# A change to a kernel

A Trainium2 kernel in Tile for eight cores. Each change is traced through the code before it is run; then its result is given, and at the end why.

## The inputs

From the reference program:

~~~python
D_MODEL = 1024
BATCH = 1
SEQ = 512
DEPTH = 2
N_BRANCH = 4
HEAD_DIM = 64
BRANCH_WIDTH = D_MODEL // N_BRANCH
N_HEADS = BRANCH_WIDTH // HEAD_DIM
NORM_EPS = 1e-6
RW_DECAY_LORA = 64
RW_AAA_LORA = 64
RW_GATE_LORA = 128
RW_DECAY_SCALE = 0.606531
RW_LN_EPS = 64e-5
SB_BLOCK = 128
RET_CHUNK = 128
RET_GN_EPS = 1e-5
ROPE_BASE = 10000.0
CONV_WIDTH = 31
CONV_LN_EPS = 1e-5
D_FF = 2816
N_EXPERTS = 8
TOP_K = 2
D_FF_EXPERT = 1408
MOE_BLOCK = 256
RW_IN = 3 * BRANCH_WIDTH + RW_DECAY_LORA + RW_AAA_LORA + RW_GATE_LORA
SB_IN = 3 * BRANCH_WIDTH
RET_IN = 4 * BRANCH_WIDTH
CONV_IN = 2 * BRANCH_WIDTH
N_IN = RW_IN + SB_IN + RET_IN + CONV_IN
MIX_SPLITS = [RW_IN, RW_IN + SB_IN, RW_IN + SB_IN + RET_IN]
RW_SPLITS = [BRANCH_WIDTH, 2 * BRANCH_WIDTH, 3 * BRANCH_WIDTH,
             3 * BRANCH_WIDTH + RW_DECAY_LORA, 3 * BRANCH_WIDTH + RW_DECAY_LORA + RW_AAA_LORA]
kernel_name = "hybrid_rwkv7_stickbreak_retnet_conformer_moe"
~~~

The reference program's inputs, by name, type and shape, before any split over the cores:

~~~text
x: bfloat16 [1, 512, 1024]
norm_mix: bfloat16 [2, 1024]
w_in: bfloat16 [2, 1024, 3328]
rw_mu: bfloat16 [2, 1024]
rw_w0: bfloat16 [2, 256]
rw_w2: bfloat16 [2, 64, 256]
rw_a0: bfloat16 [2, 256]
rw_a2: bfloat16 [2, 64, 256]
rw_g2: bfloat16 [2, 128, 256]
rw_k_k: bfloat16 [2, 256]
rw_k_a: bfloat16 [2, 256]
rw_r_k: bfloat16 [2, 4, 64]
rw_ln_w: bfloat16 [2, 256]
rw_ln_b: bfloat16 [2, 256]
sb_q_norm: bfloat16 [2, 64]
sb_k_norm: bfloat16 [2, 64]
ret_gn: bfloat16 [2, 256]
conv_dw: bfloat16 [2, 31, 256]
conv_b: bfloat16 [2, 256]
conv_ln_w: bfloat16 [2, 256]
conv_ln_b: bfloat16 [2, 256]
w_gate: bfloat16 [2, 4, 1024, 1024]
w_branch: bfloat16 [2, 4, 256, 1024]
w_out: bfloat16 [2, 1024, 1024]
norm_ffn: bfloat16 [2, 1024]
ffn_w1: bfloat16 [1, 1024, 2816]
ffn_w3: bfloat16 [1, 1024, 2816]
ffn_w2: bfloat16 [1, 2816, 1024]
router: bfloat16 [1, 1024, 8]
moe_w1: bfloat16 [1, 8, 1024, 1408]
moe_w3: bfloat16 [1, 8, 1024, 1408]
moe_w2: bfloat16 [1, 8, 1408, 1024]
~~~

## The kernel

This version passes the check below. Parts that the changes do not touch are left out, as marked.

~~~python
import numpy as np
import ml_dtypes
from concourse import mybir
import concourse.bass as bass
BF = mybir.dt.bfloat16
F32 = mybir.dt.float32
AF = mybir.ActivationFunctionType
OP = mybir.AluOpType
ALL = ("core_a", "core_b", "hbm")
GROUPS = [list(range(8))]
S = 512
D = 1024
# ... lines 13 to 24 left out
def _consts():
# ... lines 26 to 53 left out
    for r in range(8):
# ... lines 55 to 61 left out
        kk = np.arange(S)
# ... lines 63 to 74 left out
    ol = np.zeros((8, 128, 8), np.float32)
    for r in range(8):
        ol[r, :, :r] = 1
    c["onel"] = ol
# ... lines 79 to 94 stand in the diff
        def ps(shape=(128, 512), dt=F32, tag="po"):
            return PS.tile(list(shape), dt, name="bank_" + tag, tag=tag)
        def pr(shape=(128, 512), dt=F32):
            return ps(shape, dt, "pr")
        loads = {}
        def load(pool, name, shape, dt, src, eng=None, tag=None):
            t_ = pool.tile(list(shape), dt, name=name, tag=tag or name, bufs=2 if tag == "wi" else 1)
            loads[name] = (eng or nc.sync).dma_start(out=t_[:], in_=src)
            return t_
        def cload(name, dt, per_core=False):
            src = cd[name]
# ... lines 106 to 114 left out
        identb = cload("ident", BF)
        pcol = {}
        for nm in ("norm_mix", "norm_ffn"):
            t_ = CP.tile([128, 2, 8], BF, name="pb_" + nm)
            for l in range(2):
                (nc.sync if nm == "norm_mix" and l == 0 else nc.gpsimd).dma_start(
                    out=t_[:, l], in_=ins[nm][l].rearrange("(j p) -> p j", p=128))
            f_ = CP.tile([128, 2, 8], F32, name="pf_" + nm)
# ... lines 123 to 139 stand in the diff
            wi = WP.tile([128, 8, 1152], BF, name="wi", tag="wi", bufs=2)
            cols = [(0, 0, 64), (64, 256, 64), (128, 512, 64), (192, 1280, 64), (576, 2048, 64), (704, 1792, 64),
                    (832, 1024, 64), (896, 2560, 64), (960, 1536, 64), (1024, 2304, 64)]
            for dst, so, n in cols[:3]:
                nc.sync.dma_start(out=wi[:, :, dst:dst + n], in_=src[:, :, bass.ds(h64 + so, n)])
            nc.sync.dma_start(out=wi[:, :, 256:512], in_=src[:, :, 768:1024])
# ... lines 146 to 152 left out
            wc = WP.tile([128, 8, 2, 4, 32], BF, name="wc")
# ... lines 154 to 156 left out
        def load_params():
            def col(name, src, n, L=2, off=0, dyn=None, dst=None):
                t_ = CP.tile([128, L], BF, name="pb_" + name)
                a = src if dyn is None else src[:, bass.ds(dyn + off, n)]
                nc.gpsimd.dma_start(out=t_[0:n, :], in_=a.rearrange("l c -> c l"))
                f_ = CP.tile([128, L], F32, name="pf_" + name)
                V.tensor_copy(f_[0:n, :], t_[0:n, :])
                pcol[name] = f_
            mu = ins["rw_mu"]
            t_ = CP.tile([128, 4, 2], BF, name="pb_mu")
# ... lines 167 to 173 left out
            V.tensor_copy(muf[:], t_[:])
            omu = CP.tile([128, 4, 2], F32, name="omu")
            V.tensor_scalar(omu[:], muf[:], -1.0, 1.0, op0=OP.mult, op1=OP.add)
            pcol["mu"], pcol["omu"] = muf, omu
            for nm in ("rw_w0", "rw_a0", "rw_k_k", "rw_k_a", "rw_ln_w", "rw_ln_b", "ret_gn"):
                col(nm, ins[nm], 64, dyn=h64g)
# ... lines 180 to 186 stand in the diff
            V.tensor_scalar(ka[:], pcol["rw_k_a"][0:64], -0.5, 1.0, op0=OP.mult, op1=OP.add)
# ... lines 188 to 198 stand in the diff
            for l in range(2):
                for s in range(4):
                    st = (30 - s) % 4
                    n = 8 if s < 3 else 7
                    src = ins["conv_dw"][l][st:31:4, bass.ds(pidg * 32, 32)]
                    nc.gpsimd.dma_start(out=dwb[32 * s:32 * s + 32, l, 8 - n:8], in_=src.rearrange("m c -> c m"))
# ... lines 205 to 207 left out
        wi, wc = load_win(0)
# ... lines 209 to 212 left out
            g2 = WP.tile([128, 64], BF, name="rg2")
# ... lines 214 to 228 left out
        sel4 = CP.tile([128, 32], F32, name="sel4")
        V.tensor_copy(sel4[:], identb[:, 0:32])
        for s in range(1, 4):
            V.tensor_tensor(sel4[:], sel4[:], identb[:, 32 * s:32 * s + 32], op=OP.add)
        def load_merge(l):
            wg = WP.tile([128, 4, 8, 128], BF, name="wg")
# ... lines 235 to 245 stand in the diff
        mergew = load_merge(0)
        oneh = cload("oneh", F32, True)
        onel = cload("onel", F32, True)
# ... lines 249 to 258 left out
        def allgather(dst, src):
            with tc.collective(replica_groups=GROUPS, shared_outs=[dst[:]], sems=1) as cc:
                (rv,) = cc.sems
                inc = cc.remote_dma_broadcast_einops(dst[:], src[:], remote_sem=rv, repeat="R p f -> S p R f")
                cc.wait_inc(rv, inc, acquire=[dst[:]])
        def alltoall(dst, src):
            with tc.collective(replica_groups=GROUPS, shared_outs=[dst[:]], sems=1) as cc:
# ... lines 266 to 274 stand in the diff
        hT = hTp[:, :, 2:S + 2]
        zero1 = CP.tile([128, 1], F32, name="zero1")
        V.memset(zero1[:], 0.0)
        def first_norm():
            ss = P.tile([128, 4], F32, name="ss0")
            rs = P.tile([128, 4], F32, name="rs0")
# ... lines 281 to 288 stand in the diff
            for j in range(8):
                p_ = ps((128, 512), BF)
                for b in range(4):
                    T.transpose(p_[:, 128 * b:128 * b + 128], xs[:, b, 128 * j:128 * j + 128], identb[:])
                if j % 2:
                    A.activation(hT[:, j], p_[:], AF.Copy, scale=pcol["norm_mix"][:, 0, j:j + 1])
                else:
                    V.tensor_scalar(hT[:, j], p_[:], pcol["norm_mix"][:, 0, j:j + 1], None, op0=OP.mult)
            p_ = ps((128, 512), BF)
            xo = P.tile([128, 4, 128], BF, name="xo", tag="send")
            V.tensor_copy(xo[:], xt[:, :, bass.ds(pidv * 128, 128)])
# ... lines 300 to 330 stand in the diff
            pc = lambda n, p=64: pcol[n][0:p, l:l + 1]
            f4 = lambda a: a.rearrange("p c t -> p (c t)")
# ... lines 333 to 351 stand in the diff
                for j in range(8):
                    T.matmul(p_[0:m], lhsT=wi[:, j, c0:c0 + m], rhs=hT[:, j], start=(j == 0), stop=(j == 7))
                return p_
# ... lines 355 to 361 stand in the diff
                A.activation(e[0:n], p_[0:n, 2:258], AF.Copy, scale=pcol["omu"][0:n, idx, l:l + 1])
                V.scalar_tensor_tensor(o[0:n], p_[0:n, 1:257], pcol["mu"][0:n, idx, l:l + 1], e[0:n], op0=OP.mult, op1=OP.add)
                return o
            rk = shifted(projh(0), 128, 0, t256("rk", p=128))
            wa = shifted(projh(256), 128, 2, t256("wa", p=128))
            pqg = projq(832)
            psk = proj(192, 64)
            gg = shifted(projh(384), 128, 3, t256("gg", p=128))
            vv = shifted(projh(128, 64), 64, 1, P.tile([64, 256], BF, name="vv"))
            r_ = rk[0:64]
            k_ = t256("k_")
# ... lines 373 to 397 stand in the diff
                V.tensor_copy(tw2[:], wa[64:128])
                pz = pr()
                T.matmul(pz[0:64, 0:256], lhsT=w2t[0:64], rhs=tw[0:64], start=True, stop=True)
                T.matmul(pz[0:64, 256:512], lhsT=a2t[0:64], rhs=tw2[:], start=True, stop=True)
                lw = t256("lw")
                A.activation(lw[:], pz[0:64, 0:256], AF.Tanh, scale=0.5, bias=pc("rw_w0"))
                ta = t256("ta")
                A.activation(ta[:], pz[0:64, 256:512], AF.Tanh, scale=0.5, bias=pc("rw_a0"))
# ... lines 406 to 413 stand in the diff
                A.activation(Pi[:], L_[:], AF.Exp, scale=-1.0)
                Pp = t256("Pp")
                V.tensor_tensor(Pp[:], L_[:], lw[:], op=OP.subtract)
                A.activation(Pp[:], Pp[:], AF.Exp)
                km = t256("km")
                V.tensor_scalar(km[:], ta[:], pc("rw_k_a"), pc("omka"), op0=OP.mult, op1=OP.add)
# ... lines 420 to 434 left out
                mtx = P.tile([128, 4096], BF, name="mtx", tag="big2")
                MT = mtx[:, 0:1024].rearrange("p (c q t) -> p c q t", c=2, q=4)
                xm = mtx[:, 1024:2048].rearrange("p (q c t) -> p q c t", q=4, c=2)
                tok = mtx[:, 2048:2560].rearrange("p (c q t) -> p c q t", c=2, q=4)
# ... lines 439 to 442 left out
                for q in range(1):
                    V.tensor_tensor(xm[:, q], pX[:], invm[:, q].unsqueeze(1).to_broadcast([128, 2, 128]), op=OP.mult)
                for c in range(2):
                    cs = slice(128 * c, 128 * c + 128)
                    p_ = pr()
                    arc = ar[:, c].rearrange("p a t -> p (a t)")
# ... lines 449 to 454 stand in the diff
                X, Xt = xm[:, 0], xt16
                Ti, Tti = b2("Ti0"), b2("Tti0")
                V.tensor_tensor(f4(Ti[:]), f4(X), id4[:], op=OP.add)
                V.tensor_tensor(f4(Tti[:]), f4(Xt[:]), id4[:], op=OP.add)
                ptA = pr((128, 2, 4, 64), BF)
# ... lines 460 to 468 left out
                for q in range(3):
# ... lines 470 to 475 left out
                    if q < 2:
                        A.activation(Xn[:], pn[:], AF.Copy)
                        A.activation(Xtn[:], pnt[:], AF.Copy)
                        X, Xt = Xn, Xtn
# ... lines 480 to 510 left out
                gh = b2("gh")
# ... lines 512 to 531 left out
                allgather(sg, se)
                pe = pr((128, 2, 128))
                for c in range(2):
# ... lines 535 to 547 stand in the diff
                gate = t256("gate", BF)
                A.activation(gate[:], pbg[0:64, 256:512], AF.Copy)
                s0 = P.tile([64, 64], BF, name="s0")
                V.tensor_scalar(s0[:], sg[:, bass.ds((pidv // 2) * 2, 1), :].rearrange("p o k -> p (o k)"), flag[:], None, op0=OP.mult)
                psC = pr((128, 64))
# ... lines 553 to 569 stand in the diff
                om = mix[:, 0:1536].bitcast(F32)
                at = mix[:, 1536:2304]
                for q, (o, n, co) in enumerate(((0, 256, 0), (256, 512, 257))):
                    p_ = ps()
                    T.matmul(p_[:, 0:n], lhsT=qs[:, 128 * q:128 * q + 128], rhs=ks[:, 0:n], start=True, stop=False)
                    T.matmul(p_[:, 0:n], lhsT=identb[:], rhs=sbneg[:, o:o + n], start=False, stop=True)
# ... lines 576 to 580 left out
                rq2 = t256("rq2", p=128)
                V.tensor_tensor(rq2[:], prq[:, 0:256], rotq[:], op=OP.mult)
                rq = t256("rq", BF)
                V.tensor_tensor(rq[:], rq2[0:64], rq2[64:128], op=OP.add)
                prk = proj(576)
                rk2 = ring("sf", "rk2", [128, S])
# ... lines 587 to 614 stand in the diff
                        T.matmul(pvt[:, b], lhsT=hT[:, j, 128 * b:128 * b + 128], rhs=wi[:, j, 960:1088], start=(j == 0), stop=(j == 7))
                vt = mix[:, 3072:3584].rearrange("p (b c) -> p b c", b=4)
                A.activation(vt, pvt[:], AF.Copy)
                ptt = ps((128, 6, 128), BF)
                for j in range(6):
                    T.transpose(ptt[:, j], at[:, 128 * j:128 * j + 128], identb[:])
# ... lines 621 to 627 left out
                qoff = [0, 0, 128, 128]
                coff = [0, 256, 512, 640]
                qn = [256, 256, 128, 128]
                rs_ = mix[:, 2304:3072]
                for js, o, n in (((0, 1), 0, 512), ((2, 3), 512, 256)):
                    p_ = ps()
# ... lines 634 to 702 stand in the diff
            for i in range(4):
                p_ = ps()
                pv_ = p_[:].rearrange("p (k b i) -> p b k i", k=4, b=2)
                for h in range(4):
                    if i == 0:
                        T.matmul(p_[:].rearrange("p (b t) -> p b t", b=2), lhsT=wb[0:64, 0, h],
                                 rhs=rb[0:64, 2 * h:2 * h + 2, 0:256], start=(h == 0), stop=(h == 3))
                    elif i < 3:
                        base, c0 = ((64, 0), (0, 256))[i - 1]
# ... lines 712 to 722 left out
            G.tensor_tensor(mg[2][:], mg[2][:], mg[3][:], op=OP.add)
            mb = ring("b1", "mb", [128, S], BF)
            V.tensor_tensor(mb[:], mg[0][:], mg[2][:], op=OP.add)
            rm = P.tile([128, 8, S], BF, name="rm", tag="big0")
            allgather(rm, mb)
            p_ = ps()
# ... lines 729 to 739 stand in the diff
            hid = P.tile([128, nt, S], BF, name="hid", tag="hid")
            for f in range(nt):
                m = min(128, nf - 128 * f)
                p1, p3 = ps(), ps()
                for j in range(8):
                    T.matmul(p1[0:m], lhsT=w1[:, j, 128 * f:128 * f + m], rhs=hT[:, j], start=(j == 0), stop=(j == 7))
                for j in range(8):
                    T.matmul(p3[0:m], lhsT=w3[:, j, 128 * f:128 * f + m], rhs=hT[:, j], start=(j == 0), stop=(j == 7))
                th = ring("sf", "fth", [128, S])
# ... lines 749 to 761 left out
            rx = P.tile([128, 8, S], BF, name="rx", tag="big2")
            alltoall(rx, sx)
            p_ = ps()
            for r in range(8):
                T.matmul(p_[:], lhsT=identb[:], rhs=rx[:, r], start=(r == 0), stop=(r == 7))
            V.scalar_tensor_tensor(xown[:], p_[:], 0.5, xown[:], op0=OP.mult, op1=OP.add)
# ... lines 768 to 775 stand in the diff
                    T.matmul(pl[:, b], lhsT=xg[:, j, 128 * b:128 * b + 128], rhs=rt2[:, j], start=(j == 0), stop=(j == 7))
            for b in range(4):
# ... lines 778 to 785 stand in the diff
            lgl, lg, mx, le, ge = t48("lgl"), t48("lg"), t48("mx"), t48("le"), t48("ge")
            V.tensor_copy(lgl[:], pl[:, :, 8:16])
            V.tensor_tensor(lg[:], pl[:, :, 0:8], lgl[:], op=OP.add)
            V.tensor_tensor(le[:], lg[:], oneh[:].unsqueeze(1).to_broadcast([128, 4, 8]), op=OP.mult)
            lo = t4("lo")
# ... lines 791 to 801 left out
            for b in range(1, 4):
                T.matmul(pp[:, b:4], lhsT=onesb[:], rhs=selb[:, 0:4 - b], start=False, stop=(b == 3))
            for b in range(4):
                T.matmul(pp[:, 4:5], lhsT=onesb[:], rhs=selb[:, b:b + 1], start=(b == 0), stop=(b == 3))
            pos = t4("pos")
            V.scalar_tensor_tensor(pos[:], pp[:, 0:4], 1.0, sel[:], op0=OP.add, op1=OP.mult)
# ... lines 808 to 816 stand in the diff
            V.scalar_tensor_tensor(gt_[:], lo[:], 2.0, mx[:, :, 0], op0=OP.mult, op1=OP.subtract)
            V.tensor_tensor(gt_[:], gt_[:], mx[:, :, 1], op=OP.subtract)
            V.tensor_tensor(gt_[:], gt_[:], rs[:], op=OP.mult)
            A.activation(gt_[:], gt_[:], AF.Tanh, scale=0.5)
            V.tensor_scalar(gt_[:], gt_[:], 0.25, 0.25, op0=OP.mult, op1=OP.add)
            sx = P.tile([128, 8, S], BF, name="sx", tag="big0")
            gain = pcol["norm_ffn"]
            def experts(s0, n, first):
# ... lines 825 to 850 left out
                for t0, m in ms:
# ... lines 852 to 854 left out
                    g_ = ring("b1", "pgt", [128, S], BF)
                    V.tensor_copy(g_[0:m], p_[0:m])
                    pgt.append(g_)
                for f in range(nt):
# ... lines 859 to 862 left out
                    th = ring("sf", "mth", [128, n])
# ... lines 864 to 887 left out
            for s0 in range(CAP, S, CAP):
                with tc.If(rc > s0):
                    experts(s0, min(CAP, S - s0), False)
            rx = P.tile([128, 8, S], BF, name="rx", tag="big2")
            alltoall(rx, sx)
            p_ = ps()
            for r in range(8):
# ... lines 895 to 904 stand in the diff
        norm_from(send_x(), pcol["norm_ffn"][:, 0])
        ffn(fw1, fw3, fw2, 352)
        xg = send_x()
        mw1 = load(WP, "mw1", [128, 8, 1408], BF, ins["moe_w1"][0, 0].rearrange("(j p) c -> p j c", p=128))
        mw3 = load(WP, "mw3", [128, 8, 1408], BF, ins["moe_w3"][0, 0].rearrange("(j p) c -> p j c", p=128))
# ... lines 910 to 912 left out
        V.tensor_tensor(rtf[:], rt[:], pcol["norm_ffn"][:, 1].unsqueeze(2).to_broadcast([128, 8, 8]), op=OP.mult)
        V.tensor_copy(rt2[:, :, 0:8], rtf[:])
        V.tensor_tensor(rt2[:, :, 8:16], rtf[:], rt2[:, :, 0:8], op=OP.subtract)
        lastn = norm_from(xg, pcol["norm_mix"][:, 1])
        tc.add_manual_dep(loads["mw1"].ins, lastn.ins.name, mybir.DependencyInfo(mybir.DependencyClass.Sync, mybir.DependencyReason.DATA), reason="after the exchange")
# ... lines 918 to 924 stand in the diff
            for j in range(8):
                T.transpose(p_[:, 128 * j:128 * j + 128], xf[:, j, 128 * b:128 * b + 128], identb[:])
            if b % 2:
                A.activation(ot[:, b], p_[:], AF.Copy)
# ... lines 929 to 931 left out
~~~

## The check

Each version is built for the chip and then run in the instruction-level simulator with its race detector on. The run must end, and the outputs must be finite and agree with the reference within bounds. A version can fail by a data race, a semaphore race, a deadlock, NaN or inf, wrong values, a read of memory that it has not written, or a refusal by the build. The simulator fills memory that was never written with NaN and refuses most reads of bytes that still belong to an earlier tile. Tile gives a tile its slot at its first write; tiles of one tag take their slots in the order in which the code first writes them, while other ready work may be reordered; a deadlock over slots is found when the kernel is built.

## Change 1, to the kernel above

~~~diff
--- before.py
+++ after.py
@@ -79,16 +79,17 @@
     c["ltri"] = lt.astype(bf)
     c["iota"] = np.tile(np.arange(192, dtype=np.float32), (128, 1)).astype(bf)
     return c
-def kernel(tc, ins, outs, dbg=None):
+def kernel(tc, ins, outs):
     nc = tc.nc
     V, A, G, T = nc.vector, nc.scalar, nc.gpsimd, nc.tensor
     pid = nc.sync.partition_id()
     pidv = nc.vector.partition_id()
     h64 = (pid // 2) * 64
-    b64 = (pidv % 2) * 64
     pidg = nc.gpsimd.partition_id()
     h64g = (pidg // 2) * 64
-    b256 = (pidv % 2) * 256
+    pidt = nc.tensor.partition_id()
+    o64 = (pidt % 2) * 64
+    o256 = (pidt % 2) * 256
     cd = {k: nc.inline_tensor(v, name="cst_" + k) for k, v in _consts().items()}
     with tc.sbuf_pool(name="cst", bufs=1) as CP, tc.sbuf_pool(name="wt", bufs=1) as WP, \
             tc.sbuf_pool(name="act", bufs=1) as P, tc.psum_pool(name="ps", bufs=4) as PS:
@@ -123,17 +124,12 @@
             for l in range(2):
                 V.tensor_copy(f_[:, l], t_[:, l])
             pcol[nm] = f_
-        onesf = CP.tile([128, 128], F32, name="onesf")
+        onesf = CP.tile([128, 1], F32, name="onesf")
         V.memset(onesf[:], 1.0)
-        nhalf = CP.tile([128, 4], F32, name="nhalf")
+        nhalf = CP.tile([128, 8], F32, name="nhalf")
         V.memset(nhalf[:], -0.5)
         onesb = CP.tile([128, 128], BF, name="onesb")
         V.memset(onesb[:], 1.0)
-        epsc = {}
-        for nm, v in (("n6", 1e-6), ("rw", 64e-5), ("n5", 1e-5), ("one", 1.0), ("l12", 0.5 * float(np.log(1e12)))):
-            e = CP.tile([128, 1], F32, name="eps_" + nm)
-            V.memset(e[:], v)
-            epsc[nm] = e
         w_in = ins["w_in"]
         def load_win(l):
             src = w_in[l].rearrange("(j p) c -> p j c", p=128)
@@ -180,7 +176,9 @@
             col("rw_r_k", ins["rw_r_k"].rearrange("l h c -> l (h c)"), 64, dyn=h64g)
             col("sb_q_norm", ins["sb_q_norm"], 64)
             col("sb_k_norm", ins["sb_k_norm"], 64)
-            col("conv_b", ins["conv_b"], 32, dyn=pidg * 32)
+            cvb = CP.tile([1, 2, 32], BF, name="cvb")
+            nc.gpsimd.dma_start(out=cvb[:], in_=ins["conv_b"][:, bass.ds(pidg * 32, 32)].unsqueeze(0))
+            pcol["conv_b"] = cvb
             for nm in ("rw_w0", "rw_a0"):
                 V.tensor_scalar(pcol[nm][0:64], pcol[nm][0:64], 0.5, None, op0=OP.mult)
             ka = CP.tile([64, 2], F32, name="omka")
@@ -188,11 +186,11 @@
             V.tensor_scalar(pcol["rw_k_a"][0:64], pcol["rw_k_a"][0:64], 0.5, None, op0=OP.mult)
             pcol["omka"] = ka
             for nm in ("conv_ln_w", "conv_ln_b"):
-                t_ = CP.tile([32, 2, 8], BF, name="pb_" + nm)
+                t_ = CP.tile([64, 2, 4], BF, name="pb_" + nm)
                 for l in range(2):
-                    nc.gpsimd.dma_start(out=t_[:, l], in_=ins[nm][l].rearrange("(j p) -> p j", p=32))
-                f_ = CP.tile([32, 2, 8], F32, name="pf_" + nm)
-                V.tensor_copy(f_[:], t_[:])
+                    nc.gpsimd.dma_start(out=t_[:, l], in_=ins[nm][l].rearrange("(j p) -> p j", p=64))
+                f_ = CP.tile([64, 2, 4], F32, name="pf_" + nm)
+                V.tensor_scalar(f_[:], t_[:], 0.5, None, op0=OP.mult)
                 pcol[nm] = f_
             dwb = CP.tile([128, 2, 8], BF, name="dwb")
             V.memset(dwb[:], 0.0)
@@ -235,11 +233,8 @@
             for i in range(4):
                 nc.sync.dma_start(out=wg[:, i], in_=ins["w_gate"][l, i].rearrange("(j p) c -> p j c", p=128))
             wb = WP.tile([128, 4, 4, 128], BF, name="wb")
-            for i, base in ((0, 0), (1, 64), (2, 0)):
+            for i, base in ((0, 0), (1, 64), (2, 0), (3, 64)):
                 nc.sync.dma_start(out=wb[base:base + 64, i], in_=ins["w_branch"][l, i].rearrange("(h p) c -> p h c", p=64))
-            for g in range(2):
-                nc.sync.dma_start(out=wb[64 + 32 * g:96 + 32 * g, 3],
-                                  in_=ins["w_branch"][l, 3, 128 * g:128 * g + 128, :].rearrange("(j p) c -> p j c", p=32))
             wo = WP.tile([128, 8, 128], BF, name="wo")
             nc.sync.dma_start(out=wo[:], in_=ins["w_out"][l].rearrange("(j p) c -> p j c", p=128))
             return wg, wb, wo
@@ -266,9 +261,19 @@
                 (rv,) = cc.sems
                 inc = cc.remote_dma_broadcast_einops(dst[:], src[:], remote_sem=rv, rearrange="R p S f -> S p R f")
                 cc.wait_inc(rv, inc, acquire=[dst[:]])
-        def rsqrt_ps(out, pst, scale, eps_ap, tmp):
-            A.activation(tmp, pst, AF.Ln, scale=scale, bias=eps_ap)
-            A.activation(out, tmp, AF.Exp, scale=-0.5)
+        def rsqrt_cols(src, n, nm):
+            r = P.tile([128, n], F32, name=nm)
+            hi = P.tile([128, n], BF, name=nm + "h")
+            lo = P.tile([128, n], BF, name=nm + "l")
+            G.tensor_tensor(r[:], src, nhalf[:, 0:n], op=OP.pow)
+            V.tensor_copy(hi[:], r[:])
+            V.tensor_tensor(lo[:], r[:], hi[:], op=OP.subtract)
+            return hi, lo
+        def bcast(out, parts, i0, n, m):
+            for i in range(n):
+                for k, r in enumerate(parts):
+                    T.matmul(out[:, 128 * i:128 * i + 128], lhsT=r[:, i0 + i:i0 + i + 1].to_broadcast([128, m]), rhs=identb[:],
+                             start=(k == 0), stop=(k == len(parts) - 1))
         xown = P.tile([128, S], F32, name="xown")
         hTp = P.tile([128, 8, S + 2], BF, name="hTp")
         V.memset(hTp[:, :, 0:2], 0.0)
@@ -281,8 +286,8 @@
             junk = P.tile([128, D], BF, name="junk", tag="big1")
             for b in range(4):
                 A.activation(junk[:], xt[:, b], AF.Square, accum_out=ss[:, b:b + 1])
-            A.activation(rs[:], ss[:], AF.Ln, scale=1.0 / D, bias=epsc["n6"][:])
-            A.activation(rs[:], rs[:], AF.Exp, scale=-0.5)
+            V.tensor_scalar(rs[:], ss[:], 1.0 / D, 1e-6, op0=OP.mult, op1=OP.add)
+            G.tensor_tensor(rs[:], rs[:], nhalf[:, 0:4], op=OP.pow)
             xs = P.tile([128, 4, D], BF, name="xs", tag="big2")
             for b in range(4):
                 V.tensor_scalar(xs[:, b], xt[:, b], rs[:, b:b + 1], None, op0=OP.mult)
@@ -300,31 +305,32 @@
             for b in range(4):
                 T.transpose(p_[:, 128 * b:128 * b + 128], xo[:, b], identb[:])
             V.tensor_copy(xown[:], p_[:])
+        def row_rs(xg, nm):
+            ss = P.tile([128, 4], F32, name=nm + "s")
+            V.reduce_sum(ss[:], xg[:, :, S:S + 8].rearrange("p r (k b) -> p b r k", k=2), axis=mybir.AxisListType.XY)
+            V.tensor_scalar(ss[:], ss[:], 1.0 / D, 1e-6, op0=OP.mult, op1=OP.add)
+            rs = P.tile([128, 4], F32, name=nm)
+            G.tensor_tensor(rs[:], ss[:], nhalf[:, 0:4], op=OP.pow)
+            return rs
         def norm_from(xg, gain):
-            sq = P.tile([128, 8, S], BF, name="sq", tag="big1")
+            rs = row_rs(xg, "nrs")
+            rsb = P.tile([128, 4], BF, name="nrsb")
+            V.tensor_copy(rsb[:], rs[:])
             xs = P.tile([128, 8, S], BF, name="xg2", tag="big2")
-            pss = ps()
             for j in range(8):
-                if j % 2:
-                    V.tensor_tensor(sq[:, j], xg[:, j], xg[:, j], op=OP.mult)
-                else:
-                    A.activation(sq[:, j], xg[:, j], AF.Square)
-                T.matmul(pss[:], lhsT=onesb[:], rhs=sq[:, j], start=(j == 0), stop=(j == 7))
-                V.tensor_scalar(xs[:, j], xg[:, j], gain[:, j:j + 1], None, op0=OP.mult)
-            lnt = ring("sf", "lnt", [128, S])
-            table_b()
+                V.tensor_scalar(xs[:, j], xg[:, j, 0:S], gain[:, j:j + 1], None, op0=OP.mult)
+            pb = pr()
+            bcast(pb, (rsb,), 0, 4, 128)
             rr = ring("b1", "rr", [128, S], BF)
-            rsqrt_ps(rr[:], pss[:], 1.0 / D, epsc["n6"][:], lnt[:])
+            A.activation(rr[:], pb[:], AF.Copy)
             for j in range(8):
                 last = V.tensor_tensor(hT[:, j], xs[:, j], rr[:], op=OP.mult)
             return last
-        RB = {"rf": 10, "sf": 5, "b1": 6, "rb": 12}
+        RB = {"rf": 10, "sf": 4, "b1": 6, "rb": 12}
         def ring(tag, name, shape, dt=F32):
             return P.tile(list(shape), dt, name=name, tag=tag, bufs=RB[tag])
         def t256(name, dt=F32, p=64, n=256):
             return ring("rf" if dt == F32 else "rb", name, [p, n], dt)
-        def table_b():
-            A.preload_act_table_set("natural_log_exp_and_others")
         def layer(l):
             w2t, a2t, g2t = lora
             wg, wb, wo = mergew
@@ -333,19 +339,27 @@
             v2 = lambda t_: t_.rearrange("p (c t) -> p c t", c=2)
             send = P.tile([128, S], BF, name="send", tag="send")
             mix = P.tile([128, 5632], BF, name="mix", tag="hid")
-            hx = P.tile([128, 8, 516], BF, name="hx", tag="big1")
-            hh = hx[:, :, 0:258]
-            hq = hx[:, :, 258:514]
-            for g in range(2):
-                V.tensor_copy(hh[:, 4 * g:4 * g + 4], hTp[:, 4 * g:4 * g + 4, bass.ds(b256, 258)])
-            for g in range(2):
-                for j in range(4 * g, 4 * g + 4):
-                    V.tensor_copy(hq[:, j].rearrange("p (k i) -> p k i", k=4),
-                                  hT[:, j].rearrange("p (k i) -> p k i", k=4)[:, :, bass.ds(b64, 64)])
+            def groupnorm(src, eps, nm, pool):
+                st = P.tile([128, 2, 6], F32, name=nm + "st")
+                mv = P.tile([128, 2, 2], F32, name=nm + "mv")
+                rs = P.tile([128, 2], F32, name=nm + "rs")
+                for c in range(2):
+                    V.bn_stats(st[:, c], src[:, c])
+                for c in range(2):
+                    V.bn_aggr(mv[:, c], st[:, c])
+                V.tensor_scalar(rs[:], mv[:, :, 1], eps, None, op0=OP.add)
+                G.tensor_tensor(rs[:], rs[:], nhalf[:, 0:2], op=OP.pow)
+                yn = ring("rb", nm, [128, 2, 64], BF)
+                for c in range(2):
+                    V.tensor_scalar(yn[:, c], src[:, c], mv[:, c, 0:1], rs[:, c:c + 1], op0=OP.subtract, op1=OP.mult)
+                pT = pool((128, 256), BF)
+                for c in range(2):
+                    T.transpose(pT[0:64, 128 * c:128 * c + 128], yn[:, c], identb[:])
+                return pT
             def projh(c0, m=128):
                 p_ = pr()
                 for j in range(8):
-                    T.matmul(p_[0:m, 0:258], lhsT=wi[:, j, c0:c0 + m], rhs=hh[:, j], start=(j == 0), stop=(j == 7))
+                    T.matmul(p_[0:m, 0:258], lhsT=wi[:, j, c0:c0 + m], rhs=hTp[:, j, bass.ds(o256, 258)], start=(j == 0), stop=(j == 7))
                 return p_
             def proj(c0, m=128):
                 p_ = ps()
@@ -355,7 +369,8 @@
             def projq(c0):
                 p_ = ps()
                 for j in range(8):
-                    T.matmul(p_[:, 0:256], lhsT=wi[:, j, c0:c0 + 128], rhs=hq[:, j], start=(j == 0), stop=(j == 7))
+                    T.matmul(p_[:, 0:256].rearrange("p (k i) -> p k i", k=4), lhsT=wi[:, j, c0:c0 + 128],
+                             rhs=hT[:, j].rearrange("p (k i) -> p k i", k=4)[:, :, bass.ds(o64, 64)], start=(j == 0), stop=(j == 7))
                 return p_
             def shifted(p_, n, idx, o):
                 e = t256("sh", p=128)
@@ -373,25 +388,26 @@
             V.tensor_copy(k_[:], rk[64:128])
             kk0 = t256("kk0")
             V.tensor_scalar(kk0[:], k_[:], pc("rw_k_k"), None, op0=OP.mult)
-            nsq = ring("sf", "nsq", [64, 512])
-            A.activation(nsq[:, 256:512], kk0[:], AF.Square)
-            A.activation(nsq[:, 0:256], pqg[0:64, 0:256], AF.Square)
-            ksq = ring("sf", "ksq", [64, 512])
-            A.activation(ksq[:], psk[0:64], AF.Square)
-            pn1 = pr()
-            T.matmul(pn1[0:64], lhsT=onesf[0:64, 0:64], rhs=nsq[:], start=True, stop=True)
-            pn2 = pr()
-            T.matmul(pn2[0:64], lhsT=onesf[0:64, 0:64], rhs=ksq[:], start=True, stop=True)
-            nrm = ring("sf", "nrm", [128, 512])
-            V.tensor_scalar(nrm[0:64, 0:256], pn1[0:64, 0:256], 1.0 / 64, 1e-6, op0=OP.mult, op1=OP.add)
-            V.tensor_scalar(nrm[0:64, 256:512], pn1[0:64, 256:512], 1e-24, 1e12, op0=OP.max, op1=OP.mult)
-            V.tensor_scalar(nrm[64:128], pn2[0:64], 1.0 / 64, 1e-6, op0=OP.mult, op1=OP.add)
-            A.activation(nrm[:], nrm[:], AF.Ln)
-            last_b = A.activation(nrm[:], nrm[:], AF.Exp, scale=-0.5)
+            ksq0 = t256("ksq0")
+            A.activation(ksq0[:], kk0[:], AF.Square)
+            pn1 = pr((128, 8))
+            for c in range(2):
+                T.matmul(pn1[:, c:c + 1], lhsT=ksq0[:, 128 * c:128 * c + 128], rhs=onesf[0:64, 0:1], start=True, stop=True)
+            ss1 = P.tile([128, 2], F32, name="ss1")
+            V.tensor_scalar(ss1[:], pn1[:, 0:2], 1e-24, None, op0=OP.max)
+            rkk1 = rsqrt_cols(ss1[:], 2, "rs1")
             sbx = P.tile([128, 2048], F32, name="sbx", tag="big0")
             qs = sbx[0:64, 0:256]
             ks = sbx[0:64, 256:768]
-            with tc.issue_after(last_b.ins):
+            qsq = sbx[0:64, 1540:1796]
+            rgt = P.tile([64, 256], BF, name="rgt")
+            A.activation(qsq, pqg[0:64, 0:256], AF.Square)
+            ksq = ring("sf", "ksq", [64, 512])
+            A.activation(ksq[:], psk[0:64], AF.Square)
+            A.activation(qs, pqg[0:64, 0:256], AF.Copy, scale=pc("sb_q_norm"))
+            A.activation(rgt[:], pqg[64:128, 0:256], AF.Copy)
+            V.tensor_scalar(ks, psk[0:64], pc("sb_k_norm"), None, op0=OP.mult)
+            if True:
                 tw = t256("tw", BF)
                 tw2 = t256("tw2", BF)
                 A.activation(tw[0:64], wa[0:64], AF.Tanh)
@@ -406,8 +422,10 @@
                 V.tensor_scalar(lw[:], lw[:], -0.5 * 0.606531, -0.5 * 0.606531, op0=OP.mult, op1=OP.add)
                 L_ = t256("L_")
                 V.tensor_tensor_scan(L_[:], scanm[:], lw[:], 0.0, op0=OP.mult, op1=OP.add)
+                pkb = pr()
+                bcast(pkb[0:64], rkk1, 0, 2, 64)
                 kk = t256("kk")
-                V.scalar_tensor_tensor(kk[:], kk0[:], 1e6, nrm[0:64, 256:512], op0=OP.mult, op1=OP.mult)
+                V.tensor_tensor(kk[:], kk0[:], pkb[0:64, 0:256], op=OP.mult)
                 Pc = t256("Pc")
                 A.activation(Pc[:], L_[:], AF.Exp)
                 Pi = t256("Pi")
@@ -449,6 +467,31 @@
                     T.matmul(p_[:, 0:256], lhsT=be[:, cs], rhs=arc, start=True, stop=True)
                     T.matmul(p_[:, 256:512], lhsT=ke[:, cs], rhs=arc, start=True, stop=True)
                     V.tensor_tensor(MT[:, c].rearrange("p a t -> p (a t)"), p_[:], mask4[:], op=OP.mult)
+                pa_, pb_ = ps(), ps()
+                for k, p_ in ((1, pb_), (0, pa_)):
+                    for j in range(8):
+                        T.matmul(p_[:], lhsT=wc[:, j, k].rearrange("p s c -> p (s c)"), rhs=hT[:, j], start=(j == 0), stop=(j == 7))
+                th = ring("b1", "cth", [128, S], BF)
+                A.activation(th[:], pb_[:], AF.Tanh, scale=0.5)
+                u0 = ring("b1", "u0", [128, S], BF)
+                V.scalar_tensor_tensor(u0[:], th[:], 1.0, pa_[:], op0=OP.add, op1=OP.mult)
+                u4 = P.tile([128, 32 + S], BF, name="u4")
+                G.memset(u4[:], 0.0)
+                for s in range(4):
+                    G.tensor_copy(u4[32 * s:32 * s + 32, 32 + s:32 + S], u0[32 * s:32 * s + 32, 0:S - s])
+                dwl = P.tile([128, 8, 32], BF, name="dwl")
+                for m in range(8):
+                    G.tensor_scalar(dwl[:, m], sel4[:], pcol["dw"][:, l, 7 - m:8 - m], None, op0=OP.mult)
+                pcv = ps((128, 8, 32))
+                for s in range(8):
+                    for m in range(8):
+                        o = 32 - 4 * m + 64 * s
+                        T.matmul(pcv[0:64, s], lhsT=u4[:, o:o + 64], rhs=dwl[:, m], start=(m == 0), stop=False)
+                    T.matmul(pcv[0:64, s], lhsT=onesb[0:1, 0:64], rhs=pcol["conv_b"][:, l], start=False, stop=True)
+                cu = P.tile([64, 8, 32], BF, name="cu")
+                A.activation(cu[:], pcv[0:64], AF.Copy)
+                cr = P.tile([64, 8, 32], BF, name="cr")
+                alltoall(cr, cu)
                 b2 = lambda nm: ring("rb", nm, [128, 2, 128], BF)
                 xt16 = b2("xt16")
                 V.tensor_tensor(xt16[:], MT[:, :, 0], v2(bd16[:]), op=OP.mult)
@@ -535,13 +578,13 @@
                     T.matmul(pe[0:64, c], lhsT=gh[:, c, 0:64], rhs=MT[:, c, 1], start=True, stop=True)
                 E = P.tile([64, 2, 128], BF, name="E")
                 V.tensor_tensor(E[:], pe[0:64], ar[:, :, 1], op=OP.add)
-                rkk = t256("rkk")
+                rkk = t256("rkk", BF)
                 V.scalar_tensor_tensor(rkk[:], r_, pc("rw_r_k"), kp[:], op0=OP.mult, op1=OP.mult)
                 tg = t256("tg", BF, p=128)
                 A.activation(tg[:], gg[:], AF.Tanh, scale=0.5)
                 V.tensor_scalar(tg[:], tg[:], 0.5, 0.5, op0=OP.mult, op1=OP.add)
                 pbg = pr()
-                T.matmul(pbg[0:64, 0:256], lhsT=onesf[0:64, 0:64], rhs=rkk[:], start=True, stop=True)
+                T.matmul(pbg[0:64, 0:256], lhsT=onesb[0:64, 0:64], rhs=rkk[:], start=True, stop=True)
                 T.matmul(pbg[0:64, 256:512], lhsT=g2t[:], rhs=tg[:], start=True, stop=True)
                 bon = t256("bon")
                 V.tensor_tensor(bon[:], pbg[0:64, 0:256], vb, op=OP.mult)
@@ -553,17 +596,51 @@
                 T.matmul(psC[0:64], lhsT=phi[:, 0], rhs=s0[:], start=True, stop=True)
                 s1 = P.tile([64, 64], BF, name="s1")
                 V.scalar_tensor_tensor(s1[:], psC[0:64], pend[:, 0:1], st1f[:], op0=OP.mult, op1=OP.add)
-                py = pr((128, 2, 128))
-                for c in range(2):
-                    T.matmul(py[0:64, c], lhsT=tok[:, c, 1], rhs=MT[:, c, 3], start=True, stop=False)
-                    T.matmul(py[0:64, c], lhsT=gh[:, c, 64:128], rhs=MT[:, c, 1], start=False, stop=False)
-                    T.matmul(py[0:64, c], lhsT=(s0, s1)[c][:], rhs=E[:, c], start=False, stop=True)
-                yr = mtx[0:64, 2560:3584].bitcast(F32)
-                ylast = A.activation(yr[:, 0:256], f4(py[0:64]), AF.Copy)
-                V.scalar_tensor_tensor(qs, pqg[0:64, 0:256], pc("sb_q_norm"), nrm[0:64, 0:256], op0=OP.mult, op1=OP.mult)
-                V.scalar_tensor_tensor(ks, psk[0:64], pc("sb_k_norm"), nrm[64:128], op0=OP.mult, op1=OP.mult)
-                rgt = t256("rgt")
-                V.tensor_copy(rgt[:], pqg[64:128, 0:256])
+                py = pr((128, 2, 64))
+                for c in range(2):
+                    T.matmul(py[:, c], lhsT=MT[:, c, 3], rhs=tok[:, c, 1], start=True, stop=False)
+                    T.matmul(py[:, c], lhsT=MT[:, c, 1], rhs=gh[:, c, 64:128], start=False, stop=False)
+                    T.matmul(py[:, c], lhsT=E[:, c], rhs=(s0, s1)[c][:], start=False, stop=True)
+                bg = t256("bg")
+                V.scalar_tensor_tensor(bg[:], bon[:], pc("rw_ln_b"), gate[:], op0=OP.add, op1=OP.mult)
+                glw = t256("glw")
+                V.tensor_scalar(glw[:], gate[:], pc("rw_ln_w"), None, op0=OP.mult)
+                pyT = groupnorm(py, 64e-5, "gy", pr)
+                V.tensor_tensor(glw[:], pyT[0:64, 0:256], glw[:], op=OP.mult)
+                V.tensor_tensor(send[0:64, 0:256], glw[:], bg[:], op=OP.add)
+                cst = P.tile([64, 6], F32, name="cst")
+                cmv = P.tile([64, 2], F32, name="cmv")
+                crf = cr[:].rearrange("p r c -> p (r c)")
+                V.bn_stats(cst[:], crf)
+                V.bn_aggr(cmv[:], cst[:])
+                crs = P.tile([64, 1], F32, name="crs")
+                V.tensor_scalar(crs[:], cmv[:, 1:2], 1e-5, None, op0=OP.add)
+                G.tensor_tensor(crs[:], crs[:], nhalf[0:64, 0:1], op=OP.pow)
+                cn = t256("cn", BF)
+                V.tensor_scalar(cn[:], crf, cmv[:, 0:1], crs[:], op0=OP.subtract, op1=OP.mult)
+                pct = ps((128, 4, 64), BF)
+                for q in range(4):
+                    T.transpose(pct[0:64, q], cn[:, 64 * q:64 * q + 64], identb[0:64, 0:64])
+                ch = ring("rf", "ch", [64, 4, 64])
+                V.tensor_tensor(ch[:], pct[0:64], pcol["conv_ln_w"][:, l].unsqueeze(2).to_broadcast([64, 4, 64]), op=OP.mult)
+                V.tensor_tensor(ch[:], ch[:], pcol["conv_ln_b"][:, l].unsqueeze(2).to_broadcast([64, 4, 64]), op=OP.add)
+                cth = ring("rf", "cth2", [64, 4, 64])
+                A.activation(cth[:], ch[:], AF.Tanh)
+                V.scalar_tensor_tensor(send[64:128, 256:512].rearrange("p (q f) -> p q f", q=4), cth[:], 1.0, ch[:], op0=OP.add, op1=OP.mult)
+                pn2 = ps((128, 8))
+                for c in range(2):
+                    T.matmul(pn2[:, c:c + 1], lhsT=qsq[:, 128 * c:128 * c + 128], rhs=onesf[0:64, 0:1], start=True, stop=True)
+                for c in range(4):
+                    T.matmul(pn2[:, 2 + c:3 + c], lhsT=ksq[:, 128 * c:128 * c + 128], rhs=onesf[0:64, 0:1], start=True, stop=True)
+                ss2 = P.tile([128, 6], F32, name="ss2")
+                V.tensor_scalar(ss2[:], pn2[:, 0:6], 1.0 / 64, 1e-6, op0=OP.mult, op1=OP.add)
+                rqk = rsqrt_cols(ss2[:], 6, "rs2")
+                pqb = ps()
+                bcast(pqb[0:64], rqk, 0, 2, 64)
+                V.tensor_tensor(qs, qs, pqb[0:64, 0:256], op=OP.mult)
+                pkb2 = ps()
+                bcast(pkb2[0:64], rqk, 2, 4, 64)
+                V.tensor_tensor(ks, ks, pkb2[0:64], op=OP.mult)
                 C = sbx[:, 768:1538]
                 V.memset(C[:, 256:257], 1.0)
                 V.memset(C[:, 769:770], 1.0)
@@ -587,28 +664,6 @@
                 V.tensor_tensor(rk2[:], prk[:], rot[:], op=OP.mult)
                 rkr = ring("b1", "rkr", [64, S], BF)
                 V.tensor_tensor(rkr[:], rk2[0:64], rk2[64:128], op=OP.add)
-                pa_, pb_ = ps(), ps()
-                for k, p_ in ((1, pb_), (0, pa_)):
-                    for j in range(8):
-                        T.matmul(p_[:], lhsT=wc[:, j, k].rearrange("p s c -> p (s c)"), rhs=hT[:, j], start=(j == 0), stop=(j == 7))
-                th = ring("b1", "cth", [128, S], BF)
-                A.activation(th[:], pb_[:], AF.Tanh, scale=0.5)
-                u0 = ring("b1", "u0", [128, S], BF)
-                V.scalar_tensor_tensor(u0[:], th[:], 1.0, pa_[:], op0=OP.add, op1=OP.mult)
-                u4 = P.tile([128, 32 + S], BF, name="u4")
-                G.memset(u4[:], 0.0)
-                for s in range(4):
-                    V.tensor_copy(u4[32 * s:32 * s + 32, 32 + s:32 + S], u0[32 * s:32 * s + 32, 0:S - s])
-                dwl = P.tile([128, 8, 32], BF, name="dwl")
-                for m in range(8):
-                    G.tensor_scalar(dwl[:, m], sel4[:], pcol["dw"][:, l, 7 - m:8 - m], None, op0=OP.mult)
-                pcv = ps()
-                for m in range(8):
-                    T.matmul(pcv[0:32], lhsT=dwl[:, m], rhs=u4[:, 32 - 4 * m:32 - 4 * m + S], start=(m == 0), stop=(m == 7))
-                cu = ring("b1", "cu", [32, S], BF)
-                A.activation(cu[:], pcv[0:32], AF.Identity, bias=pcol["conv_b"][0:32, l:l + 1])
-                cr = P.tile([32, 8, 64], BF, name="cr")
-                alltoall(cr, cu[:].rearrange("p (s f) -> p s f", s=8))
                 pvt = ps((128, 4, 128))
                 for b in range(4):
                     for j in range(8):
@@ -634,69 +689,25 @@
                     for j in js:
                         T.matmul(p_[:, coff[j] % 512:coff[j] % 512 + qn[j]], lhsT=rkr[:, 128 * j:128 * j + 128], rhs=rq[:, qoff[j]:256], start=True, stop=True)
                     V.tensor_tensor(rs_[:, o:o + n], p_[:, 0:n], retd[:, o:o + n], op=OP.mult)
-                pro = ps()
+                pro = ps((128, 2, 64))
                 for j in range(4):
-                    T.matmul(pro[0:64, qoff[j]:256], lhsT=vt[:, j, 64:128], rhs=rs_[:, coff[j]:coff[j] + qn[j]], start=(j == 0), stop=(j == 3))
-                A.activation(yr[:, 256:512], pro[0:64, 0:256], AF.Copy)
+                    T.matmul(pro[:, 1], lhsT=rs_[:, coff[j] + qn[j] - 128:coff[j] + qn[j]], rhs=vt[:, j, 64:128], start=(j == 0), stop=(j == 3))
+                for j in range(2):
+                    T.matmul(pro[:, 0], lhsT=rs_[:, coff[j]:coff[j] + 128], rhs=vt[:, j, 64:128], start=(j == 0), stop=(j == 1))
                 tgt = t256("tgt")
                 A.activation(tgt[:], rgt[:], AF.Tanh, scale=0.5)
                 V.scalar_tensor_tensor(tgt[:], tgt[:], 1.0, rgt[:], op0=OP.add, op1=OP.mult)
                 V.tensor_scalar(tgt[:], tgt[:], pc("ret_gn"), 0.5, op0=OP.mult, op1=OP.mult)
+                prT = groupnorm(pro, 1e-5, "gr", ps)
+                V.tensor_tensor(send[0:64, 256:512], prT[0:64, 0:256], tgt[:], op=OP.mult)
                 gts = []
                 for i in range(4):
                     p_ = ps()
                     for j in range(8):
                         T.matmul(p_[:], lhsT=wg[:, i, j], rhs=hT[:, j], start=(j == 0), stop=(j == 7))
                     g_ = mix[:, 3584 + 512 * i:4096 + 512 * i]
-                    glast = A.activation(g_, p_[:], AF.Tanh, scale=0.5)
+                    A.activation(g_, p_[:], AF.Tanh, scale=0.5)
                     gts.append(g_)
-                pm = ps()
-                for r in range(8):
-                    T.matmul(pm[0:32, 0:64], lhsT=onesb[0:32, 0:32], rhs=cr[:, r], start=(r == 0), stop=(r == 7))
-                cm = P.tile([32, 64], F32, name="cm")
-                V.tensor_scalar(cm[:], pm[0:32, 0:64], -1.0 / 256, None, op0=OP.mult)
-                cc_ = ring("sf", "cc_", [32, 8, 64])
-                V.tensor_tensor(cc_[:], cr[:], cm[:].unsqueeze(1).to_broadcast([32, 8, 64]), op=OP.add)
-                csq = ring("sf", "csq", [32, 8, 64])
-                A.activation(csq[:], cc_[:], AF.Square)
-                pv2 = ps()
-                for r in range(8):
-                    T.matmul(pv2[0:32, 0:64], lhsT=onesf[0:32, 0:32], rhs=csq[:, r], start=(r == 0), stop=(r == 7))
-                pm2 = pr()
-                T.matmul(pm2[0:64, 256:512], lhsT=onesf[0:64, 0:64], rhs=yr[:, 256:512], start=True, stop=True)
-                T.matmul(pm2[0:64, 0:256], lhsT=onesf[0:64, 0:64], rhs=yr[:, 0:256], start=True, stop=True)
-                yc = ring("sf", "yc", [64, 512])
-                V.scalar_tensor_tensor(yc[:], pm2[0:64], -1.0 / 64, yr, op0=OP.mult, op1=OP.add)
-                ysq = ring("sf", "ysq", [64, 512])
-                sqi = A.activation(ysq[:], yc[:], AF.Square)
-                pv3 = pr()
-                T.matmul(pv3[0:64], lhsT=onesf[0:64, 0:64], rhs=ysq[:], start=True, stop=True)
-            with tc.issue_after(sqi.ins), tc.issue_after(glast.ins):
-                table_b()
-                crs = P.tile([32, 64], F32, name="crs")
-                A.activation(crs[:], pv2[0:32, 0:64], AF.Ln, scale=1.0 / 256, bias=epsc["n5"][0:32])
-                A.activation(crs[:], crs[:], AF.Exp, scale=-0.5)
-                V.tensor_tensor(cc_[:], cc_[:], crs[:].unsqueeze(1).to_broadcast([32, 8, 64]), op=OP.mult)
-                V.tensor_tensor(cc_[:], cc_[:], pcol["conv_ln_w"][:, l].unsqueeze(2).to_broadcast([32, 8, 64]), op=OP.mult)
-                V.tensor_tensor(cc_[:], cc_[:], pcol["conv_ln_b"][:, l].unsqueeze(2).to_broadcast([32, 8, 64]), op=OP.add)
-                cth = ring("sf", "cth2", [32, 8, 64])
-                V.tensor_scalar(cth[:], cc_[:], -1.0, 40.0, op0=OP.mult, op1=OP.min)
-                A.activation(cth[:], cth[:], AF.Exp)
-                A.activation(cth[:], cth[:], AF.Ln, bias=epsc["one"][0:32])
-                A.activation(cth[:], cth[:], AF.Exp, scale=-1.0)
-                for g in range(2):
-                    V.tensor_tensor(send[64 + 32 * g:96 + 32 * g, 256:512].rearrange("p (j f) -> p j f", j=4),
-                                    cc_[:, 4 * g:4 * g + 4], cth[:, 4 * g:4 * g + 4], op=OP.mult)
-                A.activation(ysq[:, 0:256], pv3[0:64, 0:256], AF.Ln, scale=1.0 / 64, bias=epsc["rw"][0:64])
-                A.activation(ysq[:, 256:512], pv3[0:64, 256:512], AF.Ln, scale=1.0 / 64, bias=epsc["n5"][0:64])
-                A.activation(ysq[:], ysq[:], AF.Exp, scale=-0.5)
-                V.tensor_tensor(yc[:], yc[:], ysq[:], op=OP.mult)
-                V.tensor_scalar(yc[:, 0:256], yc[:, 0:256], pc("rw_ln_w"), pc("rw_ln_b"), op0=OP.mult, op1=OP.add)
-                V.tensor_tensor(yc[:, 0:256], yc[:, 0:256], bon[:], op=OP.add)
-                V.tensor_tensor(send[0:64, 0:256], yc[:, 0:256], gate[:], op=OP.mult)
-                V.tensor_tensor(send[0:64, 256:512], yc[:, 256:512], tgt[:], op=OP.mult)
-            if dbg == "send" and l == 0:
-                return send
             rb = P.tile([128, 8, S], BF, name="rb", tag="big0")
             allgather(rb, send)
             mg = []
@@ -729,11 +740,21 @@
             for j in range(8):
                 T.matmul(p_[:], lhsT=wo[:, j], rhs=rm[:, j], start=(j == 0), stop=(j == 7))
             V.scalar_tensor_tensor(xown[:], p_[:], 0.5, xown[:], op0=OP.mult, op1=OP.add)
-        def send_x():
-            xb = ring("b1", "xb", [128, S], BF)
-            V.tensor_copy(xb[:], xown[:])
-            xg = P.tile([128, 8, S], BF, name="xg", tag="big0")
-            allgather(xg, xb)
+        def send_x(final=False):
+            n = S if final else S + 8
+            xb = P.tile([128, S + 8], BF, name="xb")
+            if not final:
+                sq = ring("b1", "xsq", [128, S], BF)
+                A.activation(sq[:], xown[:], AF.Square)
+                p_ = pr((128, 4))
+                for b in range(4):
+                    T.matmul(p_[:, b:b + 1], lhsT=sq[:, 128 * b:128 * b + 128], rhs=onesb[:, 0:1], start=True, stop=True)
+            V.tensor_copy(xb[:, 0:S], xown[:])
+            if not final:
+                V.tensor_copy(xb[:, S:S + 4], p_[:])
+                V.tensor_tensor(xb[:, S + 4:S + 8], p_[:], xb[:, S:S + 4], op=OP.subtract)
+            xg = P.tile([128, 8, n], BF, name="xg", tag="big0")
+            allgather(xg, xb[:, 0:n])
             return xg
         def ffn(w1, w3, w2, nf):
             nt = (nf + 127) // 128
@@ -768,8 +789,7 @@
         CAP = 192
         def moe(xg, rt2, w1, w3, w2):
             xtok = P.tile([128, 4, D], BF, name="xtok", tag="big1")
-            ss = P.tile([128, 4], F32, name="mss")
-            junk = P.tile([128, D], BF, name="mjunk", tag="big2")
+            rs = row_rs(xg, "mrs")
             pl = pr((128, 4, 16))
             for b in range(4):
                 for j in range(8):
@@ -778,8 +798,10 @@
                 p_ = ps((128, 1024), BF)
                 for j in range(8):
                     T.transpose(p_[:, 128 * j:128 * j + 128], xg[:, j, 128 * b:128 * b + 128], identb[:])
-                V.tensor_copy(xtok[:, b], p_[:])
-                A.activation(junk[:], p_[:], AF.Square, accum_out=ss[:, b:b + 1])
+                if b % 2:
+                    A.activation(xtok[:, b], p_[:], AF.Copy)
+                else:
+                    V.tensor_copy(xtok[:, b], p_[:])
             t4 = lambda nm, dt=F32: P.tile([128, 4], dt, name=nm)
             t48 = lambda nm: P.tile([128, 4, 8], F32, name=nm)
             bc = lambda a: a.unsqueeze(2).to_broadcast([128, 4, 8])
@@ -808,9 +830,6 @@
             V.tensor_scalar(pos[:], pos[:], -1.0, None, op0=OP.add)
             cnt = P.tile([128, 1], mybir.dt.int32, name="cnt")
             V.tensor_copy(cnt[:], pp[:, 4:5])
-            rs = t4("mrs")
-            V.tensor_scalar(rs[:], ss[:], 1.0 / D, 1e-6, op0=OP.mult, op1=OP.add)
-            G.tensor_tensor(rs[:], rs[:], nhalf[:], op=OP.pow)
             for b in range(4):
                 V.max(mx[:, b], lg[:, b])
             gt_ = t4("gt_")
@@ -895,10 +914,7 @@
                 T.matmul(p_[:], lhsT=identb[:], rhs=rx[:, r], start=(r == 0), stop=(r == 7))
             V.tensor_tensor(xown[:], xown[:], p_[:], op=OP.add)
         first_norm()
-        r = layer(0)
-        if dbg == "send":
-            nc.sync.dma_start(out=outs[0][0, 0:128, 0:512], in_=r[:])
-            return
+        layer(0)
         wi, wc = load_win(1)
         lora = load_lora(1)
         mergew = load_merge(1)
@@ -918,7 +934,7 @@
         layer(1)
         mw2 = load(WP, "mw2", [128, 11, D], BF, ins["moe_w2"][0, 0].rearrange("(j p) c -> p j c", p=128), tag="wi")
         moe(send_x(), rt2, mw1, mw3, mw2)
-        xf = send_x()
+        xf = send_x(True)
         ot = P.tile([128, 4, D], BF, name="ot", tag="big1")
         for b in range(4):
             p_ = ps((128, 1024), BF)
~~~

### Trace

1. Hunks in order.
 - Setup: `dbg` goes; `b64`/`b256` on Vector become `o64`/`o256` on the tensor engine.
 - `onesf` shrinks to [128,1], `nhalf` grows to [128,8], `epsc` goes.
 - `conv_b` becomes a row `cvb` [1,2,32]; the conv LN columns become [64,2,4], halved; branch 3 of `wb` takes the plain (h p) layout.
 - `rsqrt_cols` and `bcast` replace `rsqrt_ps`.
 - `norm_from` reads sums of squares carried in `xg[:, :, S:S+8]`; `sf` drops from 5 to 4 slots.
 - `hx` (big1) goes; `projh`/`projq` index `hTp` directly.
 - The kk, q and k norms use [128,n] columns.
 - The conv moves ahead of the inverse, token-major; `rkk` becomes bf16 in `rb`.
 - `py` and `pro` become token-major with `groupnorm`; the Ln/Exp tail goes.
 - `send_x` sends 520 columns; `moe` uses `row_rs`.

2. Can the dynamic moving operand leave `hTp`? `hTp` is [128,8,514]. `bass.ds(o256, 258)` with o256 of 0 or 256 ends at 258 or 514. For `projq`, k=4 gives i=128, and o64 of 0 or 64 ends at 64 or 128. The register belongs to `nc.tensor`, the engine that issues the matmul. Output and operand are both [.,4,64], and the values are those the copies `hh` and `hq` held. The Trainium skill does not say whether a register offset on a moving operand has its own limit; bf16 element alignment holds.

3. Does `bcast` compute a row? `lhsT=r[:, i:i+1].to_broadcast([128, m])`, rhs identity: out[x,n] is the sum over p of r[p]·I[p,n], which is r[n] on all m rows. With hi and lo, k=0 starts and k=1 accumulates. For i=1 the start clears the bank's bits, but group 0 is already finished. The Trainium skill's PSUM page says such a clear touches bits, not data, so columns 0:128 stand. The stationary step of 0 is inside the column-step range given for fast weight load.

4. kk: `pn1[:, c:c+1]` from lhsT `ksq0[:,128c:128c+128]` [64,128] and rhs `onesf[0:64,0:1]`, both fp32, gives [128,1], the sum over 64 channels. `ss1` is written to SBUF before `G.tensor_tensor(r[:], src, nhalf...)`, so GpSimd sees no PSUM operand. Max 1e-24, then power -0.5, equals the old 1e6 times (1e12·max)^-0.5. hi+lo keeps about 16 bits.

5. q and k: `qsq = sbx[0:64, 1540:1796]` lies past `C` (768:1538) and inside 2048. `qs` gets pqg·sb_q_norm early and is multiplied by `pqb` later; columns 0,1 serve q and 2..5 serve k, so `bcast(..., 2, 4, 64)` fills 512 columns. `ss2` has 6 columns and `nhalf[:,0:6]` covers it. The eps and 1/64 match the removed lines.

6. Is the `sf` ring of 4 a cycle? `ksq` is held until `pn2`; the printed next user, `rk2`, comes after it. `nsq`, `nrm`, `yc`, `ysq`, `csq`, `cc_` and `lnt` no longer take slots. In `rf`, `ksq0` dies at `pn1`, before `kk`. Around `km` the visible live ones are rk, gg, k_, ta, kk, Pc, Pi, Pp, km: nine of ten, as before. `bon`, `bg`, `glw`, `ch` and `cth` come later, and each ends in a write to `send` that needs no later `rf` tile. Lines 420 to 434 are unseen.

7. PSUM tags, four banks each: `pqg` and `psk` are now drained before the conv, where formerly the `qs` and `ks` lines held them past `py`. `pb_`, `pa_`, `pcv` follow. `pct` waits on the exchange, and later `po` tiles queue behind it. The exchange needs only `cu`, which needs `pcv`, written earlier. No circle.

8. Conv indices: `o = 32 - 4*m + 64*s`. s=0,m=0: 32; s=0,m=7: 4; s=3,m=4: 208; s=7,m=0: 480, ending at 544, the width of `u4`. The old column for token t was 32-4m+t with t=64s+x, the same. Output is [64 tokens,32]. Bias: `onesb[0:1,0:64]` against `cvb[:, l]` [1,32] adds the bias to each token with start=False inside the same group; each s group closes before the next starts. `cvb` is filled by the DMA in `load_params`, from conv_b shaped [1,2,32].

9. `alltoall(cr, cu)`: cu is (p,S,f) = [64,8,32]; the string "R p S f -> S p R f" puts sender R's 32 channels in `cr[:, R]`. Then `crf` is 256 channels per token, index 32R+c. `bn_stats` over 256, then mean and variance, eps 1e-5. The transpose of `cn[:,64q:64q+64]` uses `identb[0:64,0:64]` and gives channel 64q+p on partition p. `conv_ln_w` is loaded "(j p) -> p j" with p=64, the same channel. With both halved, (tanh(h/2)+1)·h/2 is SiLU.

10. Does the merge still match? `send[64:128, 256:512]` is q-major with channel 64q+p, and `wb[64:128, 3, h]` is row 64h+p. Both sides changed together. The column block for block index j stays 256+64j, so the unseen i==3 line reads the same places.

11. `py`: `lhsT=MT[:, c, 3]`, rhs `tok[:, c, 1]` swaps the former operands, giving [128 tokens,64]. `E[:, c]` is [64,128] and `s0` [64,64], matching K=64. The three matmuls of c=0 close before c=1 starts. In `groupnorm`, `bn_stats` and `tensor_scalar` take PSUM as their one tensor input; `rs` is in SBUF for GpSimd. yn·(ln_w·gate) + (bon+ln_b)·gate equals the old form.

12. `pro[:, 1]`: columns `coff[j]+qn[j]-128`: 128, 384, 512, 640, the second query block for all four j. `pro[:, 0]`: columns 0 and 256, the first block for j=0,1. Its start clears bits of the finished group only. That matches the old causal spans.

13. `send_x`: `p_[:, b]` is the sum over this core's 128 features for tokens 128b+p. hi goes to S:S+4, the remainder to S+4:S+8, both written before the gather. `row_rs` views (k b) with k=2, giving [p,b,r,k] reduced over the last two. That is the full sum over 1024 features. With `final`, only 0:512 is sent and read, so the unwritten tail of `xb` is never touched. `norm_from` reads `xg[:, j, 0:S]`.

14. `moe`: `rs` is now made before the transposes, and `gt_` still multiplies by `rs[:]`. Odd b uses Activation and even b Vector, into disjoint `xtok[:, b]`. `u4` copies move to GpSimd with the same partitions on both sides, SBUF only.

15. Space: big0 grows by 128 bytes, `xb`, `rgt` and `cu` add about 2 KiB, and one `sf` slot of 2048 goes along with `epsc` and `onesf`. Growth is small.

16. Weighing: no printed name is read without a writer, and none of the removed names (`hx`, `nrm`, `yr`, `epsc`, `table_b`) is left in printed lines. The riskiest access is the tensor engine's register-offset read of `hTp`, closed by `o256 = (pidt % 2) * 256` against a width of 514. The token-major conv exchange is second, closed by the matching `wb` load. The forecast is a pass, with residual doubt over builder acceptance and unseen ring lifetimes.

Verdict before the run: it passes the check (chance of passing: 77 in 100).

### Result

The version passed the check.

## Why change 1 passed

A near version deadlocked:

~~~text
concourse.bass_interp.DeadlockException: Deadlock detected!
Tile Pp_496 (needed by I-497, InstTensorTensor from kernel.py::434) is waiting for a slot of tag 'rf' of pool 'act' (bufs=10); all of that tag's slots are held by L__483, Pi_494, gg_428, k__445, kk_490, lw_478, qsq_464, rgt_463, rk_384, ta_480.
Tile rg2_1155 (needed by I-1158, InstDMACopy from kernel.py::214) is waiting for a slot of tag 'rg2' (without tag= or offset=, a tile's tag is its name) of pool 'wt' (bufs=1); all of that tag's slots are held by rg2_244.
[cut]
~~~

From that version to this one:

~~~diff
--- before.py
+++ after.py
@@ -308,5 +308,5 @@
         def row_rs(xg, nm):
             ss = P.tile([128, 4], F32, name=nm + "s")
-            V.reduce_sum(ss[:], xg[:, :, S:S + 8].bitcast(F32).rearrange("p r b -> p b r"), axis=mybir.AxisListType.X)
+            V.reduce_sum(ss[:], xg[:, :, S:S + 8].rearrange("p r (k b) -> p b r k", k=2), axis=mybir.AxisListType.XY)
             V.tensor_scalar(ss[:], ss[:], 1.0 / D, 1e-6, op0=OP.mult, op1=OP.add)
             rs = P.tile([128, 4], F32, name=nm)
@@ -400,7 +400,7 @@
             qs = sbx[0:64, 0:256]
             ks = sbx[0:64, 256:768]
-            rgt = t256("rgt")
-            qsq = t256("qsq")
-            A.activation(qsq[:], pqg[0:64, 0:256], AF.Square)
+            qsq = sbx[0:64, 1540:1796]
+            rgt = P.tile([64, 256], BF, name="rgt")
+            A.activation(qsq, pqg[0:64, 0:256], AF.Square)
             ksq = ring("sf", "ksq", [64, 512])
             A.activation(ksq[:], psk[0:64], AF.Square)
@@ -752,5 +752,6 @@
             V.tensor_copy(xb[:, 0:S], xown[:])
             if not final:
-                V.tensor_copy(xb[:, S:S + 8].bitcast(F32), p_[:])
+                V.tensor_copy(xb[:, S:S + 4], p_[:])
+                V.tensor_tensor(xb[:, S + 4:S + 8], p_[:], xb[:, S:S + 4], op=OP.subtract)
             xg = P.tile([128, 8, n], BF, name="xg", tag="big0")
             allgather(xg, xb[:, 0:n])
~~~

The tightest place is the ten-slot `rf` ring at `Pp`. The near version's message says `Pp` waits while all ten slots are held by `L_`, `Pi`, `gg`, `k_`, `kk`, `lw`, `qsq`, `rgt`, `rk` and `ta`. The only listed holders that the differing lines move are `qsq` and `rgt`, then `t256` tiles.

Tiles of one tag are first written in code order. `rgt` is last read in forming `tgt`, itself an `rf` tile first written after `Pp`, so its slot could not come back in time. `qsq` is last read by `pn2`. `pn2` comes behind `pct` in the tag `po`, and `pct` needs `cn`. `cn` comes in `rb` after the groupnorm tile formed from `py`, which likely depends on `Pp` through the left-out lines.

This version writes `qsq = sbx[0:64, 1540:1796]` and `rgt = P.tile([64, 256], BF, name="rgt")`, neither in `rf`. Eight of the listed holders remain, nine with `Pc` if it is still held, so `Pp` finds a slot, and `L_` and `lw` are not read after it in the printed lines. The `sbx` range is clear of `C`, which ends at 1538. The rule comes from the message and the stated slot order, not from a skill page. The near version's `bitcast(F32)` lines also differ, but the message does not blame them, and whether they would pass was not run.

The trace in hindsight. Step 6 decided it in part: it tested the `rf` ring and found room, but counted at `km`, not at `Pp`, where the near version stopped. It never said that `rgt` is off the ring; `qsq` appears only in step 5, as an address.

Step 6 is false in "each ends in a write to `send` that needs no later `rf` tile": `ch` needs the later `rf` tile named `cth2`, `bon` needs the later `bg`, and `bg` needs the later `glw`. These waits do close in order.

Step 6 also rested on the left-out lines 420 to 434, and no step counted `rb`, which gains `rkk`, `cn` and the groupnorm tiles. Step 15 is loose in saying that `onesf` goes: it stays, as [128,1], and is read for `pn1` and `pn2`. The pass settles both ring doubts for the build, and the builder's acceptance of the register offset in step 2. It says nothing about the chip.

To carry over. When a change gives early-written tiles a place in a shared ring, list every holder at each later tile of that tag. Where all of that tag's slots are held, check that some holder's last reader neither writes nor waits on a later tile of the same tag.
